# Reordering the early stages of each delta-rule head on the tensor engine, with the matching placement of the previous head's output-norm tail on the vector and Pool engines

A Trainium2 kernel in raw Bass, reviewed for correctness before it was run.

## The reference

~~~python
import math
import jax, jax.numpy as jnp
from jax import lax
import numpy as np
D_MODEL = 1024
BATCH = 1
SEQ = 512
DEPTH = 2
CHUNK = 64
N_HEADS_DN = 8
HEAD_DIM_DN = 128
KEY_WIDTH = N_HEADS_DN * HEAD_DIM_DN
SHORT_CONV = 4
CONV_CH = D_MODEL
DW_WIDTH = 31
D_FF = 2816
IN_COLS = 4 * KEY_WIDTH + 2 * N_HEADS_DN + 2 * CONV_CH + 2 * D_MODEL
EPS = 1e-6
kernel_name = 'hybrid_gdn_conformer_macaron_trunk'
def rmsnorm(x, w):
    xf = x.astype(jnp.float32)
    y = xf * lax.rsqrt(jnp.mean(xf * xf, axis=-1, keepdims=True) + EPS)
    return (y * w.astype(jnp.float32)).astype(x.dtype)
def l2norm(x):
    xf = x.astype(jnp.float32)
    return xf * lax.rsqrt(jnp.sum(xf * xf, axis=-1, keepdims=True) + EPS)
def swiglu(x, w_gate, w_up, w_down):
    return (jax.nn.silu(x @ w_gate) * (x @ w_up)) @ w_down
def causal_depthwise_conv(x, w):
    width = w.shape[0]
    return lax.conv_general_dilated(
        x, w[:, None, :].astype(x.dtype), window_strides=(1,),
        padding=[(width - 1, 0)], dimension_numbers=('NWC', 'WIO', 'NWC'),
        feature_group_count=x.shape[-1])
def gated_delta_chunked(q, k, v, g, beta):
    bsz, seq, heads, dk = q.shape
    dv = v.shape[-1]
    n_chunks = seq // CHUNK
    def to_chunks(t):
        return t.reshape(bsz, n_chunks, CHUNK, heads, -1).transpose(0, 3, 1, 2, 4)
    q, k, v = to_chunks(q), to_chunks(k), to_chunks(v)
    g = g.reshape(bsz, n_chunks, CHUNK, heads).transpose(0, 3, 1, 2)
    beta = beta.reshape(bsz, n_chunks, CHUNK, heads).transpose(0, 3, 1, 2)
    gc = jnp.cumsum(g, axis=-1)
    idx = jnp.arange(CHUNK)
    strict = idx[:, None] > idx[None, :]
    incl = idx[:, None] >= idx[None, :]
    diff = gc[..., :, None] - gc[..., None, :]
    decay_strict = jnp.exp(jnp.where(strict, diff, -jnp.inf))
    decay_incl = jnp.exp(jnp.where(incl, diff, -jnp.inf))
    kb = k * beta[..., None]
    m = jnp.einsum('bhnid,bhnjd->bhnij', kb, k) * decay_strict
    eye = jnp.eye(CHUNK, dtype=m.dtype)
    rhs = jnp.concatenate([v * beta[..., None], kb * jnp.exp(gc)[..., None]], axis=-1)
    sol = lax.linalg.triangular_solve(eye + m, rhs, left_side=True, lower=True)
    u, w = sol[..., :dv], sol[..., dv:]
    attn = jnp.einsum('bhnid,bhnjd->bhnij', q, k) * decay_incl
    g_last = gc[..., -1]
    qd = q * jnp.exp(gc)[..., None]
    kd = k * jnp.exp(g_last[..., None] - gc)[..., None]
    xs = tuple(jnp.moveaxis(t, 2, 0) for t in (u, w, qd, kd, attn, jnp.exp(g_last)))
    def step(state, inp):
        u_c, w_c, qd_c, kd_c, a_c, eg = inp
        v_new = u_c - jnp.einsum('bhck,bhkv->bhcv', w_c, state)
        o = jnp.einsum('bhck,bhkv->bhcv', qd_c, state) + jnp.einsum('bhij,bhjv->bhiv', a_c, v_new)
        state = state * eg[..., None, None] + jnp.einsum('bhck,bhcv->bhkv', kd_c, v_new)
        return state, o
    s0 = jnp.zeros((bsz, heads, dk, dv), jnp.float32)
    _, o = lax.scan(step, s0, xs)
    return o.transpose(1, 0, 3, 2, 4).reshape(bsz, seq, heads, dv)
def hybrid_mixer(h, w_in, qkv_conv_w, a_log, dt_bias, head_norm, w_a_out,
                 dw_conv_w, dw_conv_b, conv_norm, w_b_out, w_o):
    bsz, seq, _ = h.shape
    proj = h @ w_in
    bounds = np.cumsum([3 * KEY_WIDTH, KEY_WIDTH, N_HEADS_DN, N_HEADS_DN, 2 * CONV_CH]).tolist()
    qkv, g_out, a, b, glu, gates = jnp.split(proj, bounds, axis=-1)
    qkv = jax.nn.silu(causal_depthwise_conv(qkv, qkv_conv_w))
    q, k, v = jnp.split(qkv, 3, axis=-1)
    shp = (bsz, seq, N_HEADS_DN, HEAD_DIM_DN)
    q = l2norm(q.reshape(shp)) * (HEAD_DIM_DN ** -0.5)
    k = l2norm(k.reshape(shp))
    v = v.reshape(shp).astype(jnp.float32)
    beta = jax.nn.sigmoid(b.astype(jnp.float32))
    g = -jnp.exp(a_log.astype(jnp.float32)) * jax.nn.softplus(
        a.astype(jnp.float32) + dt_bias.astype(jnp.float32))
    o = gated_delta_chunked(q, k, v, g, beta)
    o = rmsnorm(o, head_norm) * jax.nn.silu(g_out.reshape(shp).astype(jnp.float32))
    y_a = o.reshape(bsz, seq, KEY_WIDTH).astype(h.dtype) @ w_a_out
    val, gt = jnp.split(glu, 2, axis=-1)
    c = val * jax.nn.sigmoid(gt)
    c = causal_depthwise_conv(c, dw_conv_w) + dw_conv_b
    c = jax.nn.silu(rmsnorm(c, conv_norm))
    y_b = c @ w_b_out
    gate_a, gate_b = jnp.split(gates, 2, axis=-1)
    merged = jax.nn.sigmoid(gate_a) * y_a + jax.nn.sigmoid(gate_b) * y_b
    return merged @ w_o
def setup_inputs(seed: int = 0) -> dict:
    key = jax.random.key(seed)
    ks = jax.random.split(key, 24)
    def nrm(k, shape, scale):
        return jax.random.normal(k, shape, jnp.float32) * scale
    def gain(k, shape):
        return 1.0 + 0.02 * jax.random.normal(k, shape, jnp.float32)
    dt = jnp.exp(jax.random.uniform(ks[9], (DEPTH, N_HEADS_DN), jnp.float32,
                                    minval=float(np.log(1e-3)), maxval=float(np.log(1e-1))))
    return {
        'x': nrm(ks[0], (BATCH, SEQ, D_MODEL), 1.0),
        'ffn1_norm': gain(ks[1], (DEPTH, D_MODEL)),
        'ffn1_w_gate': nrm(ks[2], (DEPTH, D_MODEL, D_FF), D_MODEL ** -0.5),
        'ffn1_w_up': nrm(ks[3], (DEPTH, D_MODEL, D_FF), D_MODEL ** -0.5),
        'ffn1_w_down': nrm(ks[4], (DEPTH, D_FF, D_MODEL), D_FF ** -0.5),
        'mix_norm': gain(ks[5], (DEPTH, D_MODEL)),
        'w_in': nrm(ks[6], (DEPTH, D_MODEL, IN_COLS), D_MODEL ** -0.5),
        'qkv_conv_w': nrm(ks[7], (DEPTH, SHORT_CONV, 3 * KEY_WIDTH), SHORT_CONV ** -0.5),
        'a_log': jnp.log(jax.random.uniform(ks[8], (DEPTH, N_HEADS_DN), jnp.float32,
                                            minval=1.0, maxval=16.0)),
        'dt_bias': dt + jnp.log(-jnp.expm1(-dt)),
        'head_norm': gain(ks[10], (DEPTH, HEAD_DIM_DN)),
        'w_a_out': nrm(ks[11], (DEPTH, KEY_WIDTH, D_MODEL), KEY_WIDTH ** -0.5),
        'dw_conv_w': nrm(ks[12], (DEPTH, DW_WIDTH, CONV_CH), DW_WIDTH ** -0.5),
        'dw_conv_b': nrm(ks[13], (DEPTH, CONV_CH), 0.02),
        'conv_norm': gain(ks[14], (DEPTH, CONV_CH)),
        'w_b_out': nrm(ks[15], (DEPTH, CONV_CH, D_MODEL), CONV_CH ** -0.5),
        'w_o': nrm(ks[16], (DEPTH, D_MODEL, D_MODEL), D_MODEL ** -0.5),
        'ffn2_norm': gain(ks[17], (DEPTH, D_MODEL)),
        'ffn2_w_gate': nrm(ks[18], (DEPTH, D_MODEL, D_FF), D_MODEL ** -0.5),
        'ffn2_w_up': nrm(ks[19], (DEPTH, D_MODEL, D_FF), D_MODEL ** -0.5),
        'ffn2_w_down': nrm(ks[20], (DEPTH, D_FF, D_MODEL), D_FF ** -0.5),
        'final_norm': gain(ks[21], (D_MODEL,)),
    }
def reference(x, ffn1_norm, ffn1_w_gate, ffn1_w_up, ffn1_w_down, mix_norm, w_in,
              qkv_conv_w, a_log, dt_bias, head_norm, w_a_out, dw_conv_w, dw_conv_b,
              conv_norm, w_b_out, w_o, ffn2_norm, ffn2_w_gate, ffn2_w_up, ffn2_w_down,
              final_norm):
    for l in range(DEPTH):
        x = x + 0.5 * swiglu(rmsnorm(x, ffn1_norm[l]), ffn1_w_gate[l], ffn1_w_up[l], ffn1_w_down[l])
        x = x + hybrid_mixer(rmsnorm(x, mix_norm[l]), w_in[l], qkv_conv_w[l], a_log[l], dt_bias[l],
                             head_norm[l], w_a_out[l], dw_conv_w[l], dw_conv_b[l], conv_norm[l],
                             w_b_out[l], w_o[l])
        x = x + 0.5 * swiglu(rmsnorm(x, ffn2_norm[l]), ffn2_w_gate[l], ffn2_w_up[l], ffn2_w_down[l])
    return rmsnorm(x, final_norm)
_drawn_inputs = setup_inputs
def setup_inputs(seed=0):
    import zlib
    import numpy as np
    out = dict(_drawn_inputs(seed))
    spreads = {}
    factors = {'ffn1_norm': 4.189,
     'mix_norm': 3.152,
     'head_norm': 24.451,
     'dw_conv_b': 11.435,
     'conv_norm': 36.358,
     'ffn2_norm': 15.62,
     'final_norm': 20.375}
    for name, (base, spread) in spreads.items():
        noise = np.random.default_rng([zlib.crc32(name.encode()), seed]).standard_normal(out[name].shape)
        drawn = base * np.exp(spread * noise) if base else spread * noise
        out[name] = __import__('jax').numpy.asarray(drawn.astype(out[name].dtype))
    for name, factor in factors.items():
        out[name] = (out[name] * factor).astype(out[name].dtype)
    return out
~~~

## The kernel before

This version passed the check below.

Parts that the change does not touch are left out, as marked.

~~~python
from contextlib import ExitStack
import numpy as np
import concourse.bass as bass
from concourse import mybir
from concourse.alu_op_type import AluOpType as ALU
P = 128
DEPTH, SEQ, D, FF, HEADS = 2, 512, 1024, 2816, 8
KT = D // P
FT = FF // P
NC = SEQ // P
TAPS, SC = 31, 4
CONV = TAPS + 1
EPS = 1e-6
SLOTS = 4
UNIT = KT * P
DSPLIT = [(0, 8), (8, 16), (16, 22)]
F32, F32R = mybir.dt.float32, mybir.dt.float32r
ACT = mybir.ActivationFunctionType
R_F1, R_D1, R_H, R_T, R_O, R_F2, R_D2, R_LAYER = 0, 11, 17, 29, 37, 39, 50, 56
V_F1, V_D1, V_H, V_T, V_O, V_F2, V_D2, V_LAYER = 0, 11, 17, 18, 24, 26, 37, 43
G_LAYER = 13
PRE = 3
T_Q, T_K, T_V, T_G, T_VAL, T_GT, T_GA, T_GB = (KT * i for i in range(8))
C_AB, N_AB = 4 * D, 16
PR_DW, PR_B, PR_CN, PR_F1, PR_MIX, PR_F2, PR_QKV, PR_FIN, PR_N = 0, 31, 32, 33, 34, 35, 36, 48, 49
HALF = SEQ // 2
I_ID, I_INCL, I_CAP, I_LOW, I_UP, I_LV = 0, 1, 2, 3, 4, 5
LEVELS, BASE = 6, 2
SIDE = 2 << BASE
GROUPS = P // SIDE
QUAD = 32
N_CONST = I_LV + LEVELS - BASE
AB_V, AB_G = 15, 13
HS_G, HS_GC, HS_NEG, HS_BETA, HS_KD, HS_GL, HS_N = 0, 1, 2, 3, 4, 5, 6
def constants():
    r, c = np.arange(P)[:, None], np.arange(P)[None, :]
    near = (c < QUAD) & (c // SIDE == r % QUAD // SIDE) & (c % SIDE < r % SIDE)
    unit = (c >= QUAD) & (c < QUAD + SIDE) & (c - QUAD == r % SIDE)
    pair = (r < 48) & (r // 16 != 1) & (c >= 64) & (c < 80) & (c - 64 == r % 16)
    mats = [r == c, r <= c, np.where(r <= c, 0.0, -1e4), np.where(c <= r, 0.0, 1e4), near | unit | pair]
    for lv in range(BASE, LEVELS):
        s = 2 << lv
        mats.append(r // s == c // s)
    return np.ascontiguousarray(np.stack(mats, 1).astype(np.float32))
class Steps:
    def __init__(self, sem, names):
        self.sem, self.names, self.at, self.n = sem, names, {x: i + 1 for i, x in enumerate(names)}, 0
        assert len(self.at) == len(names)
    def step(self, name):
        assert self.names[self.n % len(self.names)] == name, (name, self.names[self.n % len(self.names)])
        self.n += 1
        return self.sem, 1
    def after(self, rnd, name):
        return (rnd + 1) * len(self.names) + self.at[name]
PE_ORDER = "H H gr kt H kk kq H so H H H vt H H H rows H H H H H H fb H H H H H".split()
for _l in range(BASE, LEVELS):
    PE_ORDER += ("H H H " if BASE < _l < LEVELS - 1 else "H H H H " if _l == LEVELS - 1 else "").split() + f"xt{_l} y{_l} H H H xy{_l}".split()
PE_ORDER += "H H H H vn0 H H H H os0".split()
for _c in range(1, NC):
    PE_ORDER += f"H H p{_c} H H vn{_c} H H H os{_c}".split()
HALVES = 12
LATE = 10
assert PE_ORDER.count("H") == 6 * HALVES, PE_ORDER.count("H")
PE_STEPS = [x for x in PE_ORDER if x not in ("H", "so", "fb")]
PE_TAIL = ["so", "fb"]
DVE_STEPS = ["hs", "dlow", "skE", "rden", "bnk2", "neg", "NT", "dmin", "diag", "cin", "own"]
DVE_STEPS += ["z0"] + [f"z{_k}{_x}" for _k in range(1, SIDE - 1) for _x in "pa"] + ["X0", "gain", f"yd{BASE}", "attnT"]
DVE_STEPS += [f"yd{_l}" for _l in range(BASE + 1, LEVELS)]
DVE_STEPS += ["vn0", "s0"]
for _c in range(1, NC):
    DVE_STEPS += [f"r{_c}", f"vn{_c}"] + ([f"s{_c}"] if _c < NC - 1 else [])
DVE_TAIL = ["og", "vE", "oF", "olo"]
ACT_STEPS = ["ksq", "decL", "kd", "eg", "near", "decT"]
ACT_STEPS += ["n2", "n3", "n4", "n5", "sgc"]
for _l in range(BASE, LEVELS):
    ACT_STEPS += [f"XO{_l}", f"XE{_l}", f"XT{_l}"]
ACT_STEPS += ["vs", "XTF", "qsq"]
POOL_STEPS = ["qd", "rk"]
ACT_DENSE = ["q_raw", "q_tap", "k_raw", "k_tap", "v_raw", "v_tap", "g_th", "val", "gt_th"]
DVE_DENSE = ["dcol", "q1", "q2", "q3", "k1", "k2", "k3", "v1", "v2", "v3"]
def trunk(nc, x, params_in, ffn1_w_gate, ffn1_w_up, ffn1_w_down, w_in, w_ab, a_log, dt_bias, head_norm, w_a_out, w_b_out, w_o,
          ffn2_w_gate, ffn2_w_up, ffn2_w_down, consts, out):
    ds = bass.ds
    with ExitStack() as ctx:
        place = [(nc.sbuf_base + 63) // 64 * 64]
        def sb(name, shape, dt=F32):
            t = nc.alloc_sbuf_tensor_at(name, [P, *shape], dt, offset=place[0])
            place[0] += (4 * int(np.prod(shape)) + 63) // 64 * 64
            return t
        def next_phase():
            place[0] += (phase - place[0]) % (4 * P)
        phase = place[0] % (4 * P)
        cst = sb("cst", [N_CONST, P])
        ident = cst[:, I_ID, :]
        incl = cst[:, I_INCL, :]
        ones = sb("ones", [P])
        xT = sb("xT", [KT, SEQ])
        h_at = place[0]
# ... lines 99 to 109 left out
        YD = sb("YD", [2 * P])
        pcol = sb("pcol", [KT, PR_N])
        nrm = sb("nrm", [4, NC])
        pw = sb("pw", [2, NC])
        first = sb("first", [1])
        hnw = sb("hnw", [1])
# ... lines 116 to 150 left out
        (qT, kT, dec, thv, attn, qd, NT, X, XT, Y) = (
            sb(n, [SEQ]) for n in "qT kT dec thv attn qd NT X XT Y".split())
        valb, gth, sgn, sgc, og = hf[0], hf[1], sqb[0], sqb[1], ssq
        S, R, VN = (sb(n, [P]) for n in ("S", "R", "VN"))
# ... lines 155 to 162 left out
        hs = sb("hs", [HS_N, NC])
        sm = sb("sm", [9, NC])
        ksum = sb("ksum", [NC])
        dcol = sb("dcol", [PR_FIN])
# ... lines 167 to 188 left out
        bank = [ctx.enter_context(nc.psum_tensor(f"bank{i}", [P, SEQ], F32)) for i in range(8)]
        def sem(name):
            return ctx.enter_context(nc.semaphore(name))
# ... lines 192 to 264 left out
        ac_dn = Steps(sem("ac_dn"), ACT_STEPS)
        po_dn = Steps(sem("po_dn"), POOL_STEPS)
        pe_tl = Steps(sem("pe_tl"), PE_TAIL)
        ve_tl = Steps(sem("ve_tl"), DVE_TAIL)
# ... lines 269 to 277 left out
        X_TILES = 8 + 24 * DEPTH
# ... lines 279 to 286 left out
        NO = {2: (Y, 0), 3: (Y, 1), 4: (thv, 0), 5: (thv, 1)}
        unit_col = cst[:, I_UP, QUAD:QUAD + SIDE]
        rows = bank[2][:, 0:NC * side_1 * side_1].rearrange("p (r c i) -> p c r i", r=side_1, c=NC)
        def side(h):
            return slice(h * HALF, h * HALF + HALF)
# ... lines 292 to 375 left out
        def _(pe):
            def mm(o, a, b, start=True, stop=True, **kw):
                return nc.tensor.matmul(o, a, b, start=start, stop=stop, **kw)
            def three(bk, slot, kk, a_hi, a_lo, k, first, last, only=None):
                w = slice(kk * P, kk * P + P)
                r = None
                for j, (wt, at) in enumerate(((w_hi, a_hi), (w_hi, a_lo), (w_lo, a_hi))):
# ... lines 383 to 491 left out
            for l in range(DEPTH):
# ... lines 493 to 546 left out
                def stage(name, rn):
                    def ve(n, r=rn):
                        pe.wait_ge(ve_dn.sem, ve_dn.after(r, n))
                    def ac(n, r=rn):
                        pe.wait_ge(ac_dn.sem, ac_dn.after(r, n))
                    if name == "gr":
                        ve("hs")
                        for c in range(NC):
                            m = mm(bank[0][:, c * P:c * P + P], whole(hs[:, HS_GC, c:c + 1]), ident, start=(c == 0), stop=(c == NC - 1), is_transpose=True)
                        m.then_inc(*pe_dn.step(name))
                    elif name == "kt":
                        pe.wait_ge(silu_dn.sem, silu_dn.after(rn, "kT"))
                        turn(bank[1], kT, name)
                    elif name == "kk":
                        each(bank[2], kT, kT, name)
                    elif name == "kq":
                        pe.wait_ge(silu_dn.sem, silu_dn.after(rn, "qT"))
                        each(bank[3], kT, qT, name)
                    elif name == "vt":
                        pe.wait_ge(silu_dn.sem, silu_dn.after(rn, "vT"))
                        pe.wait_ge(ve_tl.sem, ve_tl.after(rn - 1, "og"))
                        turn(bank[4], va, name)
                    elif name == "rows":
                        ve("own")
                        mm(bank[2][:, 0:NC * side_1 * side_1], cst[:, I_LV, :], own.rearrange("p r c i -> p (r c i)")).then_inc(*pe_dn.step(name))
# ... lines 572 to 594 left out
                    elif name[:2] == "os":
                        c = int(name[2:])
                        t = slice(c * P, c * P + P)
                        ve(f"vn{c}")
                        pe.wait_ge(po_dn.sem, po_dn.after(rn, "qd"))
                        if c:
                            mm(bank[4][:, t], S[:, :], qd[:, t], stop=False)
# ... lines 602 to 605 left out
                    elif name[0] == "p":
                        c = int(name[1:])
                        ve(f"s{c - 1}")
                        mm(bank[0][:, 0:P], kT[:, c * P:c * P + P], S[:, :]).then_inc(*pe_dn.step(name))
                def tail(name, rn):
                    if name == "so":
                        pe.wait_ge(po_tl.sem, po_tl.after(rn, "sum"))
                        pe.wait_ge(ve_tl.sem, ve_tl.after(rn - 1, "oF"))
                        for c in range(NC):
                            m = mm(bank[5][:, c:c + 1], attn[:, c * P:c * P + P], ones[:, 0:1])
                    else:
                        pe.wait_ge(po_tl.sem, po_tl.after(rn, "rs"))
                        for c in range(NC):
                            m = nc.tensor.transpose(bank[5][:, c * P:c * P + P], whole(sm[:, 5, c:c + 1]), ident)
                    m.then_inc(*pe_tl.step(name))
                def xy(lv, rn):
# ... lines 622 to 629 left out
                def run_stage(name, rn):
                    if name.startswith("xy"):
                        xy(int(name[2:]), rn)
                    else:
                        stage(name, rn)
                def head(dense, rn, before=True):
                    s = 0
                    for name in PE_ORDER:
                        if name == "H":
                            dense_half(s, *dense)
# ... lines 640 to 653 left out
                        elif name in PE_TAIL:
                            if before:
                                tail(name, rn - 1)
                        else:
                            run_stage(name, rn)
                G0 = l * G_LAYER - 1
                head((G0, 0, l * 8), None)
                head((G0, 6, l * 8 + 1), l * 8, before=False)
                for p in range(3):
                    for half in range(2):
# ... lines 664 to 675 left out
                for m_ in range(PRE):
                    c = 2 * PRE + m_
                    first_unit(c)
                    for k in range(KT - 1):
# ... lines 680 to 685 left out
                        if m_ == 0 and k == 6:
                            pe.wait_ge(var_done, l * 4 + 3)
                            tail("so", last)
                        if m_ == 1 and k == 4:
                            tail("fb", last)
                        three(m_, c % SLOTS, k, o_hi, o_lo, k, k == 0, False)
                for m_ in range(PRE):
# ... lines 693 to 703 left out
                N = KT - PRE
# ... lines 705 to 727 left out
        def _(act):
# ... lines 729 to 806 left out
            act.wait_ge(init, 3)
            nc.scalar.activation(nrm[:, 2:4, :], pw[:, :, :], ACT.Copy, scale=pw[:, 1, 0:1])
            act.wait_ge(par_in, 16)
            first_x(0)
# ... lines 811 to 821 left out
            for l in range(DEPTH):
# ... lines 823 to 835 left out
                def dense_steps(t, Rd, c0, rd):
# ... lines 837 to 844 left out
                    if rd is None:
                        if t == 0:
                            act.wait_ge(silu_dn.sem, silu_dn.after(l * 8 + 7, "vT"))
                            act.wait_ge(pe_dn.sem, pe_dn.after(l * 8 + 7, "vt"))
                        m = t // 2 + PRE * (t % 2)
                        nc.scalar.activation(mg[:, m, :], bk[:, :], ACT.Tanh, scale=0.5).then_inc(gate_done, 1)
                    elif t < 3:
# ... lines 852 to 855 left out
                        if n == "v":
                            act.wait_ge(pe_dn.sem, pe_dn.after(rd - 1, "vt"))
                        act.wait_ge(ve_ds.sem, ve_ds.after(rd, "dcol"))
                        w = PR_QKV + 3 * (SC - 1) + t
# ... lines 860 to 914 left out
                def o_round(rn):
                    act.wait_ge(ve_tl.sem, ve_tl.after(rn, "oF"))
                    nc.scalar.activation(o_hi[:, rn % HEADS, :], og[:, :], ACT.Copy).then_inc(*ac_tl.step("ohi"))
                def head(dense, rn, held, before=True):
                    Rd, c0, rd = dense
                    gates = rd is None
# ... lines 921 to 936 left out
                    def first_tap(j):
# ... lines 938 to 940 left out
                        else:
                            nc.scalar.activation(cacc[1][:, :], c_raw[:, 1:1 + SEQ], ACT.Copy, scale=ncol[:, 1:2]).then_inc(taps, 1)
                    if before:
                        nc.scalar.activation(first[:, :], pw[:, 0, 0:1], ACT.Exp)
                    pe_("kt")
                    for c in range(NC):
                        a = nc.scalar.activation(vs[:, c * P:c * P + P], bank[1][:, c * P:c * P + P], ACT.Square, accum_out=ksum[:, c:c + 1])
# ... lines 948 to 980 left out
                    halves(4)
                    if before:
                        o_round(rn - 1)
                    turned(4)
                    if before:
                        c_square(rn - l * 8 - 1)
                    hi(Rd, c0 + 5)
                    halves(5)
                    turned(5)
                    dense_steps(2, *dense)
                    act.wait_ge(po_dn.sem, po_dn.after(rn, "rk"))
                    ve("gain")
                    pe_("vt")
                    act.wait_ge(ac_dn.sem, ac_dn.after(rn, "ksq"))
                    for c in range(NC):
                        a = nc.scalar.activation(vs[:, c * P:c * P + P], bank[4][:, c * P:c * P + P], ACT.Copy, scale=sm[:, 7, c:c + 1])
                    a.then_inc(*ac_dn.step("vs"))
                    pe_(f"xy{LEVELS - 1}")
# ... lines 999 to 1017 left out
                first_head((Rh, 0, l * 8))
                head((Rh, 6, l * 8 + 1), l * 8, (Rh, 9), before=False)
                for p in range(3):
                    for half in range(2):
# ... lines 1022 to 1040 left out
                N = KT - PRE
# ... lines 1042 to 1069 left out
        def _(dve):
# ... lines 1071 to 1179 left out
            nc.vector.memset(ones[:, :], 1.0).then_inc(init, 1)
            nc.vector.memset(pw[:, 0, :], -0.5).then_inc(init, 1)
            nc.vector.memset(pw[:, 1, :], 0.5).then_inc(init, 1)
            def first_rest(k):
                dve.wait_ge(x_in[k], 16)
# ... lines 1185 to 1207 left out
            for l in range(DEPTH):
# ... lines 1209 to 1315 left out
                def head(dense, hn, rn, before=True):
# ... lines 1317 to 1321 left out
                        if j < TAPS:
                            dve.wait_ge(taps, rn * CONV + (CONV + max(j - 1, 2)))
                            stt(out=acc[:, :], in0=src, scalar=ncol[:, j:j + 1], in1=acc[:, :], op0=ALU.mult, op1=ALU.add).then_inc(taps, 1)
                        else:
                            dve.wait_ge(taps, rn * CONV + (CONV + j))
                            tt(c_all[:, hn, :], cacc[0][:, :], cacc[1][:, :], ALU.add).then_inc(taps, 1)
                    def fill(k=1):
                        for _ in range(k):
                            if dn and tap[0] < end:
                                long_tap(tap[0], rn, hn)
                                tap[0] += 1
                    def late_tap():
                        if dn and before:
                            long_tap(late[0], rn - 1, hn - 1)
                            late[0] += 1
                    def c_sum():
                        dve.wait_ge(cf_done, l * 8 + 8)
                        dve.wait_ge(csq_in, l * 96 + 96)
                        tt(csum, csum, csq, ALU.add).then_inc(csq_done, 1)
                    def conv_input():
                        if dn:
                            dve.wait_ge(taps, rn * CONV + CONV)
                            ts(ncol[:, :], pcol[:, hn, 0:PR_FIN], 1.0, None, ALU.mult)
                            dve.wait_ge(ac_ds.sem, ac_ds.after(rn, "gt_th"))
                            stt(out=c_raw[:, TAPS - 1:], in0=gth[:, :], scalar=1.0, in1=valb[:, :], op0=ALU.add, op1=ALU.mult).then_inc(*ve_cr.step("craw"))
                    def ac(n, r=rn):
                        dve.wait_ge(ac_dn.sem, ac_dn.after(r, n))
                    def pe_(n, r=rn):
                        dve.wait_ge(pe_dn.sem, pe_dn.after(r, n))
                    def po_(n, r=rn):
                        dve.wait_ge(po_dn.sem, po_dn.after(r, n))
                    def me(n, r=rn):
                        dve.wait_ge(ve_dn.sem, ve_dn.after(r, n))
                    def conv(t, j):
                        if not dense:
                            fill()
                            return
                        conv_tap(dense[0], t, j)
                    def silu_gate():
                        if not dense:
                            fill()
                            return
                        gate_product(dense[0])
                    inside = {1: "l", 2: "l", 3: "l"}
                    ahead = "lll"
                    behind = {2: ("l", "c", "a", "oF", (0, 0)), 3: ((0, 1), "t", (0, 2), "t", "t"), 4: ((1, 0), "t", (1, 1), "olo", (1, 2)),
                              5: ("t", "t", (2, 0), "t", (2, 1), "t", (2, 2))}
                    def put(items):
                        for x in items:
                            if x == "t":
                                fill()
                            elif x in DVE_TAIL:
                                if before:
                                    tail(x, rn - 1, hn - 1)
                            elif x == "g":
                                silu_gate()
                            elif x == "l":
                                late_tap()
                            elif x == "c":
                                conv_input()
                            elif x == "a":
                                if dn:
                                    pe_("kq")
                                    tt(attn[:, :], dec[:, :], bank[3][:, :], ALU.mult).then_inc(*ve_dn.step("attnT"))
                            else:
                                conv(*x)
                    def near_blocks():
                        ac("near")
                        tt(near, near, cst[:, I_UP:I_UP + 1, 0:QUAD].broadcast_to([P, NC, QUAD]), ALU.mult).then_inc(*ve_dn.step("diag"))
                        ts(c_out[:, :, 0:1], unit_col[:, 0:1].rearrange("p (c i) -> p c i", c=1).broadcast_to([P, NC, 1]),
                           1.0, None, ALU.mult)
                        me("diag")
                        nc.vector.tensor_reduce(c_in.rearrange("p (c i) -> p c i", c=NC), near.rearrange("p c (b i) -> p c i b", i=SIDE),
                                                mybir.AxisListType.X, ALU.add).then_inc(*ve_dn.step("cin"))
                        me("cin")
                        shape = [P, side_1, NC, side_1]
                        tt(own, c_in.rearrange("p (r c i) -> p r c i", r=1, c=NC)[:, :, :, 0:side_1].broadcast_to(shape),
                           unit_col[:, 1:SIDE].rearrange("p (r c i) -> p r c i", c=1, i=1).broadcast_to(shape), ALU.mult).then_inc(*ve_dn.step("own"))
                    def near_inverse(behind):
                        pe_("rows")
                        stt(out=c_out[:, :, 1:SIDE], in0=rows[:, :, :, 0], scalar=unit_col[:, 0:1],
                            in1=unit_col[:, 1:SIDE].rearrange("p (c i) -> p c i", c=1).broadcast_to([P, NC, side_1]), op0=ALU.mult, op1=ALU.add).then_inc(*ve_dn.step("z0"))
                        for k in range(1, SIDE - 1):
                            me(f"z{k - 1}" + "a" * (k > 1))
                            n = SIDE - 1 - k
                            prod = part[:, 0:NC * n].rearrange("p (c i) -> p c i", c=NC)
                            tt(prod, rows[:, :, k:, k], c_out[:, :, k:k + 1].broadcast_to([P, NC, n]), ALU.mult).then_inc(*ve_dn.step(f"z{k}p"))
                            put(behind.get(k, ()))
                            me(f"z{k}p")
# ... lines 1411 to 1413 left out
                        tt(bank[0][:, :].rearrange("p (c b i) -> p c b i", c=NC, i=SIDE),
                           c_out.rearrange("p c (o i) -> p c o i", o=1).broadcast_to([P, NC, GROUPS, SIDE]),
                           cst[:, I_LV:I_LV + 1, :].rearrange("p o (b i) -> p o b i", i=SIDE).broadcast_to([P, NC, GROUPS, SIDE]),
                           ALU.mult).then_inc(*ve_dn.step("X0"))
                        po_("rk")
                        tt(sm[:, 7, :], sm[:, 2, :], sm[:, 3, :], ALU.mult)
                        tt(sm[:, 8, :], sm[:, 2, :], hs[:, HS_NEG, :], ALU.mult).then_inc(*ve_dn.step("gain"))
                    def level(lv):
                        if dn:
                            pe_(f"y{lv}")
                            tt(YD[:, :].rearrange("p (q c) -> p q c", q=2), bank[1][:, 0:2 * P].rearrange("p (q c) -> p q c", q=2),
                               cst[:, I_LV + lv - BASE:I_LV + lv - BASE + 1, :].broadcast_to([P, 2, P]), ALU.mult).then_inc(*ve_dn.step(f"yd{lv}"))
                        put(behind[lv])
                    if dn:
                        me("vn3", rn - 1)
                        dve.wait_ge(ab_v, (l + 1) * AB_V)
                        ts(hs[:, :, :], hsc[:, hn, :, :], 1.0, None, ALU.mult).then_inc(*ve_dn.step("hs"))
                        def first_silu(n, src, dst, th):
                            dve.wait_ge(first_th, l * 3 + n)
                            stt(out=dst[:, :], in0=th[:, :], scalar=1.0, in1=src[:, :], op0=ALU.add, op1=ALU.mult).then_inc(silu_dn.sem, 1)
                        if not before:
                            first_silu(1, ka, kT, Y)
                            first_silu(2, qa, qT, X)
                        late_tap()
                        late_tap()
                        pe_("gr")
                        for c in range(NC):
                            a = stt(out=NT[:, c * P:c * P + P], in0=bank[0][:, c * P:c * P + P], scalar=hs[:, HS_GC, c:c + 1], in1=cst[:, I_LOW, :],
                                    op0=ALU.subtract, op1=ALU.max)
                        a.then_inc(*ve_dn.step("dlow"))
                        if before:
                            tail("og", rn - 1)
                        else:
                            first_silu(3, va, va, thv)
                        ac("ksq")
                        ts(sm[:, 0, :], ksum[:, :], EPS, None, ALU.add).then_inc(*ve_dn.step("skE"))
                        me("skE")
                        nc.vector.reciprocal(sm[:, 1, :], sm[:, 0, :]).then_inc(*ve_dn.step("rden"))
                        me("rden")
                        tt(sm[:, 2, :], sm[:, 1, :], hs[:, HS_BETA, :], ALU.mult).then_inc(*ve_dn.step("bnk2"))
                        me("bnk2")
                        ts(sm[:, 6, :], sm[:, 2, :], -1.0, None, ALU.mult).then_inc(*ve_dn.step("neg"))
                        me("neg")
                        ac("decL")
                        pe_("kk")
                        for c in range(NC):
                            t = slice(c * P, c * P + P)
                            a = stt(out=NT[:, t], in0=bank[2][:, t], scalar=sm[:, 6, c:c + 1], in1=NT[:, t], op0=ALU.mult, op1=ALU.mult)
                        a.then_inc(*ve_dn.step("NT"))
                        if before:
                            tail("vE", rn - 1)
                        ac("eg")
                        for c in range(NC):
                            a = stt(out=dec[:, c * P:c * P + P], in0=bank[0][:, c * P:c * P + P], scalar=hs[:, HS_GC, c:c + 1], in1=cst[:, I_CAP, :],
                                    op0=ALU.subtract, op1=ALU.min)
                        a.then_inc(*ve_dn.step("dmin"))
                        near_blocks()
                    if dense and dn:
                        columns(*dense)
                    put("l")
                    if dn:
                        near_inverse(inside)
                    put(ahead)
                    for lv in range(BASE, LEVELS):
                        level(lv)
                    if not dn:
                        silu_gate()
                    else:
                        for c in range(NC):
                            t = slice(c * P, c * P + P)
                            if c:
                                pe_(f"p{c}")
                                stt(out=R[:, :], in0=bank[0][:, 0:P], scalar=sm[:, 8, c:c + 1], in1=vs[:, t],
                                    op0=ALU.mult, op1=ALU.add).then_inc(*ve_dn.step(f"r{c}"))
                                put("t")
                            pe_(f"vn{c}")
                            ts(VN[:, :], bank[1][:, 0:P], 1.0, None, ALU.mult).then_inc(*ve_dn.step(f"vn{c}"))
                            put(("tt", "gt", "tt", "")[c])
                            if c < NC - 1:
                                pe_(f"os{c}")
                                if c == 0:
                                    ts(S[:, :], bank[2][:, 0:P], 1.0, None, ALU.mult).then_inc(*ve_dn.step("s0"))
                                else:
                                    me(f"s{c - 1}")
                                    stt(out=S[:, :], in0=S[:, :], scalar=hs[:, HS_GL, c:c + 1], in1=bank[2][:, 0:P],
                                        op0=ALU.mult, op1=ALU.add).then_inc(*ve_dn.step(f"s{c}"))
                                put("t")
                        fill(CONV)
                        if not dense:
                            c_sum()
                def tail(name, rn, hn=None):
                    if name == "og":
                        dve.wait_ge(ac_tl.sem, ac_tl.after(rn, "osq"))
                        a = stt(out=og[:, :], in0=bank[4][:, :], scalar=hnh[:, 0:1], in1=sgc[:, :], op0=ALU.mult, op1=ALU.mult)
                    elif name == "vE":
                        dve.wait_ge(pe_tl.sem, pe_tl.after(rn, "so"))
                        a = ts(sm[:, 4, :], bank[5][:, 0:NC], P * EPS * EPS, None, ALU.add)
                    elif name == "oF":
                        dve.wait_ge(pe_tl.sem, pe_tl.after(rn, "fb"))
                        a = tt(og[:, :], og[:, :], bank[5][:, :], ALU.mult)
                    else:
# ... lines 1515 to 1518 left out
                dve.wait_ge(const_in, 16)
                head((l * 8 + 1, 1), 0, l * 8, before=False)
                for p in range(3):
                    for half in range(2):
# ... lines 1523 to 1538 left out
                ts(nrm[:, 0, :], bank[5][:, 8:8 + NC], 1.0 / D, EPS, ALU.mult, ALU.add).then_inc(var_done, 1)
                tail("og", last)
                lo(Rt, None, 8)
                lo(Rt, None, 9)
                dve.wait_ge(bc, l * 4 + 3)
                c_norm(0)
                c_norm(1)
                tail("vE", last)
                for k in range(KT):
                    if k + 2 < KT:
                        c_norm(k + 2)
                    c_rest(k)
                    if k == 1:
                        tail("oF", last)
                    if k == 3:
                        tail("olo", last, 7)
                lo(Rt, None, 10)
                gated(0)
# ... lines 1557 to 1564 left out
                N = KT - PRE
# ... lines 1566 to 1598 left out
        def _(pool):
            tt = nc.gpsimd.tensor_tensor
            for s_, n_ in ((lo_v, SLOTS), (used, SLOTS), (gs_done, 2), (ub_done, 2), (th_done, 2), (ta_done, 2),
                           (x_upd, KT), (taps, CONV), (mg_done, 1)):
                pool.sem_inc(s_, n_)
            for st in (pe_dn, ve_dn, ac_dn, po_dn, pe_tl, ve_tl, ac_tl, po_tl, silu_dn, ac_ds, ve_ds, ve_sg, ve_cr):
                pool.sem_inc(st.sem, len(st.names))
            def lo(Rd, G, c):
                pool.wait_ge(neg_done, G * 4 + (c + 1))
                pool.sem_inc(neg_seen, 1)
                pool.dma_start(out=w_lo[c % SLOTS][:, :].bitcast(F32), in_=raw[c % SLOTS][:, :], accum_op=ALU.add).then_inc(lo_g[c % SLOTS], 16)
            def sum_squares(done, sums, n, base, ms=None):
                for m in ms or range(1, n + 1):
                    pool.wait_ge(done, base * 8 + (m + 1))
                    if m > 1:
                        pool.wait_ge(sums, base * n + (m - 1))
                    tt(ssq[:, :], ssq[:, :], sqb[m % 2][:, :], ALU.add).then_inc(sums, 1)
            def inverse_root(nf):
                pool.wait_ge(var_done, nf + 1)
                tt(nrm[:, 1, :], nrm[:, 0, :], pw[:, 0, :], ALU.pow).then_inc(rs_done, 1)
            def h_rest(l, k):
                pool.wait_ge(ghi_done, l * 8 + (k + 1))
                tt(g_lo[:, k, :], hb[k % 4][:, :], g_hi[:, k, :].bitcast(F32), ALU.subtract).then_inc(hlo_g, 1)
            pool.wait_ge(init, 3)
            for l in range(DEPTH):
                inverse_root(l * 4)
                Rh = l * R_LAYER + R_H
                sum_squares(sq_done, ssq_done, KT - 1, l * 3 + 1)
                inverse_root(l * 4 + 1)
                def head(Rd, G, c0, rn, before=True):
                    def ac(n):
                        pool.wait_ge(ac_dn.sem, ac_dn.after(rn, n))
                    def ve(n):
                        pool.wait_ge(ve_dn.sem, ve_dn.after(rn, n))
                    def c_sum(m):
                        pool.wait_ge(cf_done, l * 8 + (m + 1))
                        if m > 1:
                            pool.wait_ge(csq_in, l * 96 + 16 * (m - 1))
                        pool.dma_start(out=csum, in_=csq, accum_op=ALU.add).then_inc(csq_in, 16)
                    if rn is not None:
                        if before:
                            pool.wait_ge(pe_dn.sem, pe_dn.after(rn, "gr"))
                            square_sum(rn - 1)
                        ac("eg")
                        ve("neg")
                        tt(qd[:, :], qd[:, :], qT[:, :], ALU.mult).then_inc(*po_dn.step("qd"))
                        if before:
                            mean_root(rn - 1)
                        tt(sm[:, 3, :], sm[:, 0, :], pw[:, 1, :], ALU.pow).then_inc(*po_dn.step("rk"))
                        lo(Rd, G, c0 + 3)
                    for t in range(4):
                        if rn is None and t < 2:
                            h_rest(l, 4 * t)
                            h_rest(l, 4 * t + 2)
                        lo(Rd, G, c0 + t + 4)
                        if t == 0 and before and rn > l * 8 + 1:
                            c_sum(rn - l * 8 - 1)
                def square_sum(rn):
                    pool.wait_ge(ac_dn.sem, ac_dn.after(rn, "qsq"))
                    pool.wait_ge(ac_tl.sem, ac_tl.after(rn, "osq"))
                    tt(attn[:, :], attn[:, :], dec[:, :], ALU.add).then_inc(*po_tl.step("sum"))
                def mean_root(rn):
                    pool.wait_ge(ve_tl.sem, ve_tl.after(rn, "vE"))
                    tt(sm[:, 5, :], sm[:, 4, :], pw[:, 0, :], ALU.pow).then_inc(*po_tl.step("rs"))
                Gh = l * G_LAYER - 1
                head(Rh, Gh, 0, None, before=False)
                lo(Rh, Gh, 8)
                head(Rh, Gh, 6, l * 8, before=False)
                lo(Rh, Gh, 14)
                for p in range(3):
                    for half in range(2):
                        head(Rh + p * 3 + 3, Gh + p * 3 + 3, 6 * half, l * 8 + p * 2 + (1 + half))
                        lo(Rh + p * 3 + 3, Gh + p * 3 + 3, 6 * half + 8)
                Rt = l * R_LAYER + R_T
                head(Rt, Gh + 12, 0, l * 8 + 7)
                inverse_root(l * 4 + 2)
                square_sum(l * 8 + 7)
                mean_root(l * 8 + 7)
                sum_squares(sq_done, ssq_done, KT - 1, l * 3 + 2)
                inverse_root(l * 4 + 3)
                sum_squares(sq_done, ssq_done, KT - 1, l * 3 + 3, range(1, KT - (l == DEPTH - 1)))
            for h in range(2):
                pool.wait_ge(fin_var, h + 1)
                tt(nrm[:, 1, 2 * h:2 * h + 2], nrm[:, 0, 2 * h:2 * h + 2], pw[:, 0, 0:2], ALU.pow).then_inc(fin_rs, 1)
WEIGHTS = ["ffn1_w_gate", "ffn1_w_up", "ffn1_w_down", "w_in", "w_a_out", "w_b_out", "w_o", "ffn2_w_gate", "ffn2_w_up", "ffn2_w_down"]
_INS = ["x", "params_in", "ffn1_w_gate", "ffn1_w_up", "ffn1_w_down", "w_in", "w_ab", "a_log", "dt_bias", "head_norm", "w_a_out", "w_b_out", "w_o",
        "ffn2_w_gate", "ffn2_w_up", "ffn2_w_down", "consts"]
def tiled(w):
    n, k, c = w.shape
    return w.reshape(n, k // P, P, c // P, P).transpose(0, 3, 2, 1, 4).reshape(n, c // P, P, k)
def laid_out(inputs):
    a = {name: np.asarray(v) for name, v in inputs.items()}
# ... lines 1691 to 1703 left out
def kernel(**inputs):
# ... lines 1705 to 1708 left out
    for name, a in laid_out(inputs).items():
        arrays[f"in_{name}"] = a
        args.append(nc.dram_tensor(f"in_{name}", a.shape, mybir.dt.from_np(a.dtype), kind="ExternalInput").ap())
    out = nc.dram_tensor("out_x", (2, P, KT, HALF), F32, kind="ExternalOutput").ap()
# ... lines 1713 to 1716 left out
~~~

## The change

Each head's chunk work is interleaved with dense matmul halves, and the previous head's output normalisation (`so`, `vE`, `rs`, `fb`, `oF`) is threaded through it. The change issues `kk` and `kq` directly after `kt`. It delays `vt` and `so` until after `rows`, and `fb` until just before the first inverse level, so that the tensor engine does not stall on Pool's sum. The vector engine takes `vE` inside the small near-block inverse, and Pool computes `rk` before it waits for `vE`.

~~~diff
--- before.py
+++ after.py
@@ -51,9 +51,9 @@
         self.n += 1
         return self.sem, 1
     def after(self, rnd, name):
         return (rnd + 1) * len(self.names) + self.at[name]
-PE_ORDER = "H H gr kt H kk kq H so H H H vt H H H rows H H H H H H fb H H H H H".split()
+PE_ORDER = "H H gr kt kk kq H H H H H H H H H rows vt so H H H H H H H H H H fb".split()
 for _l in range(BASE, LEVELS):
     PE_ORDER += ("H H H " if BASE < _l < LEVELS - 1 else "H H H H " if _l == LEVELS - 1 else "").split() + f"xt{_l} y{_l} H H H xy{_l}".split()
 PE_ORDER += "H H H H vn0 H H H H os0".split()
 for _c in range(1, NC):
@@ -1361,9 +1361,9 @@
                         if not dense:
                             fill()
                             return
                         gate_product(dense[0])
-                    inside = {1: "l", 2: "l", 3: "l"}
+                    inside = {1: ("l",), 2: ("vE", "l"), 3: ("l",)}
                     ahead = "lll"
                     behind = {2: ("l", "c", "a", "oF", (0, 0)), 3: ((0, 1), "t", (0, 2), "t", "t"), 4: ((1, 0), "t", (1, 1), "olo", (1, 2)),
                               5: ("t", "t", (2, 0), "t", (2, 1), "t", (2, 2))}
                     def put(items):
@@ -1459,10 +1459,8 @@
                         for c in range(NC):
                             t = slice(c * P, c * P + P)
                             a = stt(out=NT[:, t], in0=bank[2][:, t], scalar=sm[:, 6, c:c + 1], in1=NT[:, t], op0=ALU.mult, op1=ALU.mult)
                         a.then_inc(*ve_dn.step("NT"))
-                        if before:
-                            tail("vE", rn - 1)
                         ac("eg")
                         for c in range(NC):
                             a = stt(out=dec[:, c * P:c * P + P], in0=bank[0][:, c * P:c * P + P], scalar=hs[:, HS_GC, c:c + 1], in1=cst[:, I_CAP, :],
                                     op0=ALU.subtract, op1=ALU.min)
@@ -1641,11 +1639,11 @@
                             square_sum(rn - 1)
                         ac("eg")
                         ve("neg")
                         tt(qd[:, :], qd[:, :], qT[:, :], ALU.mult).then_inc(*po_dn.step("qd"))
+                        tt(sm[:, 3, :], sm[:, 0, :], pw[:, 1, :], ALU.pow).then_inc(*po_dn.step("rk"))
                         if before:
                             mean_root(rn - 1)
-                        tt(sm[:, 3, :], sm[:, 0, :], pw[:, 1, :], ALU.pow).then_inc(*po_dn.step("rk"))
                         lo(Rd, G, c0 + 3)
                     for t in range(4):
                         if rn is None and t < 2:
                             h_rest(l, 4 * t)
~~~

## The check

The check is the build for the chip, then a run in the instruction-level simulator with its race detector on. The run must end, and the outputs must be finite and agree with the reference within bounds. The ways it can end:

A. it passes
B. a data race: two accesses to the same memory (SBUF, PSUM or DRAM) that nothing orders, a PSUM bank conflict among them
C. a semaphore race: a wait that different increments can meet, or an increment or clear that is not ordered with a wait and can change what the wait sees
D. deadlock or hang: instructions wait on each other for ever, whether the build finds the cycle, the simulator stops, or the run times out
E. NaN or inf turns up in an output or on the way
F. wrong values: finite, but they differ from the reference by more than the check allows
G. a read of memory that was never written or still holds another tile's data, or an access out of bounds
H. the build refuses the kernel: no space, an operand or instruction that the hardware rules do not allow, or a check of the builder such as low-precision accumulation
I. the chip stops the program with an error

## The review, before the run

**Counts and names.** The first segment of `PE_ORDER` held 21 halves and now holds 2 + 9 + 10 = 21, so the assert on 6 * 12 = 72 still holds. `PE_STEPS` is rebuilt from the list, so `rows` becomes step 5 and `vt` step 6, and every wait goes through `after`. `PE_TAIL` keeps `so`, `fb`. `DVE_TAIL` keeps `og`, `vE`, `oF`, `olo`. The loop `for k in range(1, SIDE - 1)` runs k = 1..6, so `inside[2]` issues `vE` once per head under `if before`. The final `tail("vE", last)` is unchanged. Pool still steps `qd` then `rk`, and `sum` then `rs`.

**Deadlock.**
- `rows` waits for `own`, which no longer has `vE` ahead of it on the vector engine.
- `vE` at k = 2 waits for `so`, which the tensor engine issues right after `rows` and `vt`.
- `vt` needs `vT` and the previous `og`, both earlier. `so` needs `sum`, whose own waits are only for `gr` and the previous round's `qsq` and `osq`.
- `fb` waits for `rs`, then `vE`, then `so`. No cycle.
- Unit 0 is 12 halves. `rows`, `vt` and `so` come after 11, still before ACT can need the finished unit. `lo(Rd, G, c0 + 3)` is behind `mean_root`, but unit 3 starts only after 36 halves.

**PSUM.**
- Bank 2: `kk` follows the previous `p3`, which waited for `s2`. `rows` follows `own`, hence `NT`'s read.
- Bank 4: `vt` waits for `og`.
- Bank 5: `so` waits for the earlier `oF`. `fb` follows `vE`'s read through `rs`.
- Nothing new overlaps in the code shown.

**`sm` columns.**
- `rk` reads column 0 after `ve("neg")` and writes column 3 after the previous `gain`.
- Column 4 is rewritten by `vE` only after `so`, thus after a Pool `sum` that follows the earlier `mean_root`.
- Column 5 is rewritten after the earlier `fb`. All safe.

**`attn`.** Pool's `sum` writes it and `so` reads it. The next writer is `attnT` in `behind[2]`, after `vE` has waited for `so`. Safe.

**`dec`: the doubtful place.** `square_sum(rn - 1)` runs `tt(attn[:, :], attn[:, :], dec[:, :], ALU.add)` on Pool during head rn, after `gr` of rn. So Pool reads the previous head's squared q out of `dec` in the same window in which the vector engine starts this head. The vector engine's `dmin` loop, `stt(out=dec[:, c * P:c * P + P], ...)`, overwrites all 512 columns of `dec`.

Before the change the order was `NT`, `tail("vE", rn - 1)`, `ac("eg")`, `dmin`. `vE` waits for `so`, and `so` waits for `po_tl` `sum`. That chain put the `dmin` write after Pool's read. Now `vE` sits in `near_inverse`, after `dmin`, and nothing replaces it.

The waits left in front of `dmin`, beside the vector engine's waits on its own `skE`, `rden`, `bnk2` and `neg`, are these:
- `me("vn3", rn - 1)`, `ab_v`, `taps` and `pe_("gr")`;
- `osq`, through `og`;
- `ksq`, `decL`, `kk` and `eg`.

`gr` and `osq` are conditions for Pool's sum to start, not evidence that it ended. `kk` has no wait of its own and precedes `so`. Pool waits for `eg` after the sum, which is the wrong direction. In the code shown, only `so` and `fb` wait on `po_tl`. Weights c0 to c0+2 were issued by Pool before this sum, so the dense halves before `kk` carry no ordering either.

By timing the sum probably ends first. It is a two-input Pool add of 512 elements, about 1.1 µs by the skill page "GPSIMD Engine Reference", against `og`, four small operations and the `NT` loop. Values would then be right in the simulator, but a race detector does not accept timing. It recurs in seven of the eight heads of each layer, wherever `before` is true. A wait on `po_tl` in the omitted ACT lines before `eg` would close it, but ACT's exponential into `qd` has no evident reason for one.

**Numerics, shapes, build.** No operand, dtype or formula changes. A string became a tuple in `inside`, and `put` iterates either.

Least trusted: `dmin` overwriting `dec` against Pool's `sum`.

A 0.20, B 0.69, C 0.02, D 0.04, E 0.01, F 0.02, G 0.01, H 0.01, I 0.00

Forecast: B

## The result

The version failed with a data race.

~~~text
RaceCondition: Single-core race (core 0)
WRITE(dec_103) without proper synchronization with prior op READ(dec_103) which is Pool instruction #32, but this WRITE is only synchronized with Pool instructions through #25.
Prior Instruction I-17832 :  PL TensorTensor wait:S[ac_tl]>=3 out=[dt.float32@attn_105_set:[[512, 128], [1, 512]]] in=[dt.float32@attn_105_set:[[512, 128], [1, 512]], dt.float32@dec_103_set:[[512, 128], [1, 512]]] op=AluOpType.add  update:S[po_tl]++1
Current Instruction I-13692 : DVE TensorScalarPtr wait:S[ac_dn]>=56 out=[dt.float32@dec_103_set:[[512, 128], [1, 128]]] in=[dt.float32@bank0_set:[[512, 128], [1, 128]], dt.float32@hs_115_set+4:[[24, 128], [1, 1]], dt.float32@cst_49_set+256:[[1152, 128], [1, 128]]] op0=AluOpType.subtract reverse0=False op1=AluOpType.min reverse1=False apply_transpose=False is_tensor_scalar_addr=False is_scalar_tensor_tensor=True is_tensor_tensor_scan=False negate_second_output=False 
~~~

## The repair

A later version passed the same check. Against the failing version:

~~~diff
--- before.py
+++ after.py
@@ -1454,18 +1454,20 @@
                         me("bnk2")
                         ts(sm[:, 6, :], sm[:, 2, :], -1.0, None, ALU.mult).then_inc(*ve_dn.step("neg"))
                         me("neg")
                         ac("decL")
                         pe_("kk")
                         for c in range(NC):
                             t = slice(c * P, c * P + P)
                             a = stt(out=NT[:, t], in0=bank[2][:, t], scalar=sm[:, 6, c:c + 1], in1=NT[:, t], op0=ALU.mult, op1=ALU.mult)
                         a.then_inc(*ve_dn.step("NT"))
+                        if before:
+                            dve.wait_ge(po_tl.sem, po_tl.after(rn - 1, "sum"))
                         ac("eg")
                         for c in range(NC):
                             a = stt(out=dec[:, c * P:c * P + P], in0=bank[0][:, c * P:c * P + P], scalar=hs[:, HS_GC, c:c + 1], in1=cst[:, I_CAP, :],
                                     op0=ALU.subtract, op1=ALU.min)
                         a.then_inc(*ve_dn.step("dmin"))
                         near_blocks()
                     if dense and dn:
                         columns(*dense)
                     put("l")
~~~

## Why

**The two accesses.** The Pool access is the add in `square_sum`: `tt(attn[:, :], attn[:, :], dec[:, :], ALU.add).then_inc(*po_tl.step("sum"))`. It reads all 512 columns of `dec` for the previous head. The vector access is the `dmin` loop of the current head, `stt(out=dec[:, c * P:c * P + P], ...)`.

**Which trip.** `ACT_STEPS` has 6 + 5 + 12 + 3 = 26 names and `eg` is the fourth. The write waits for `S[ac_dn]>=56`, and 56 = (1 + 1) * 26 + 4, so it belongs to rn = 1. Its inputs `hs_115_set+4` and `cst_49_set+256` are `hs[:, HS_GC, 0:1]` and `cst[:, I_CAP, :]`, so c = 0.

The read waits for `S[ac_tl]>=3`. With the two steps seen, `osq` and `ohi`, that is (0 + 1) * 2 + 1, the `osq` of round 0. So this is `square_sum(0)`, which Pool runs inside head 1. It is the first head with `before` true.

**How the order was lost.** Before the change the vector engine ran `NT`, then `tail("vE", rn - 1)`, then `ac("eg")` and `dmin`. `vE` waits for `so`, and the tensor engine's `so` waits for `po_tl.after(rn, "sum")`. So `dmin` could not start until Pool's read had finished, although no line shown said that this was one purpose of the wait.

The change moved `vE` into `inside[2]`, which runs in `near_inverse`, after `dmin`. The remaining waits before `dmin` (among them `gr`, `osq` through `og`, `ksq`, `decL`, `kk`, `eg`) do not follow the sum. `gr` and `osq` are conditions for the sum to begin. Pool's own `ac("eg")` stands after `square_sum`.

The tool says the same: the read is Pool instruction #32, and the write is synchronized only through #25. The omitted ACT lines therefore supply no order either.

**What the move was tied to.** `so` now follows `rows`, `rows` waits for `own`, and `own` follows `dmin`. Leaving `vE` ahead of `dmin` with the new `PE_ORDER` would have made a cycle: `vE` waits for `so`, and `so` stands behind `rows`, which waits for `own` (not run).

**The repair.** `dve.wait_ge(po_tl.sem, po_tl.after(rn - 1, "sum"))` sits between `NT` and `ac("eg")` and waits on the semaphore that the Pool add itself raises. `if before:` limits it to the heads in which Pool runs `square_sum(rn - 1)`. This is a cure: the write now starts only after the read has completed, and all four `dmin` pieces follow in program order.

The wait adds no cycle: the repaired version ran to its end. The sum's own waits are for `gr` of this round and `qsq` and `osq` of the last one. None of them comes after this `dmin`.

The new `PE_ORDER`, the `inside` entries and Pool's earlier `rk` are untouched by the repair, and the version with them passed.

**Not settled.** The message reports missing order, not damaged data. No run shows whether Pool's read had in fact finished by then. The ACT line that writes `dec` under `qsq` is left out; that it does so is inferred from `square_sum` waiting for `qsq`.

## On a chip

It could do harm: the page "Trainium Architecture — The Big Picture" says that engines run in parallel and that unsynchronised concurrent access to the same memory is a real hazard. If Pool came late, it would add the new head's decay differences from `dec` into `attn`, and the previous head's output norm would be wrong without any error. Whether the timing would ever let that happen is shown by nothing above.

## The review in hindsight

The forecast was right and named the exact pair. The deciding step was to ask what the moved `vE` had been ordering besides its own data: "That chain put the `dmin` write after Pool's read." It then listed the waits left in front of `dmin` and asked whether any was evidence that the sum had ended rather than a condition for it to begin, noting that Pool's wait on `eg` is "the wrong direction". The tool's #25 against #32 agrees with that list.

One step is weaker than it looks. "By timing the sum probably ends first" compares the length of the add with the vector work, but not when Pool reaches the add. Pool first has to pass the previous head's `lo` calls, each with a `neg_done` wait. No run supports the estimate, and the forecast did not rest on it.

## What to carry to other kernels

When an instruction that waits is moved later, list every read and write between its old and new place and ask which of them relied on that wait, including through other engines. Here a wait on a tensor-engine result also protected a buffer that a third engine was reading. Separate the waits that let the reader start from those that show it has finished; only the second kind orders an overwrite. Where such an order is needed, wait directly on the reader's own completion semaphore, as the repair does.
